# A change to a kernel

A Trainium2 kernel in raw Bass. Each change is traced through the code before it is run; then its result is given, and at the end why.

## The inputs

From the reference program:

~~~python
D_MODEL = 1024
BATCH = 1
SEQ = 256
DEPTH = 1
LRU_WIDTH = 512
LRU_BLOCKS = 8
LRU_BLOCK_DIM = LRU_WIDTH // LRU_BLOCKS
LRU_C = 8.0
CONV_WIDTH = 4
GDN_HEADS = 4
GDN_DK = 128
GDN_DV = 128
GDN_CHUNK = 64
SB_HEADS = 8
SB_DH = 64
SB_BLOCK = 128
GLA_HEADS = 4
GLA_DK = 128
GLA_DV = 128
GLA_GATE_RANK = 16
GLA_TAU = 16.0
GLA_CHUNK = 16
N_BRANCHES = 4
BRANCH_WIDTH = 512
N_EXPERTS = 16
N_GROUPS = 4
EXPERTS_PER_GROUP = N_EXPERTS // N_GROUPS
TOP_K = 2
D_EXPERT = 512
LN_EPS = 1e-5
NORM_EPS = 1e-6
DN_ALPHA = (2 * DEPTH) ** 0.25
DN_BETA = (8 * DEPTH) ** -0.25
IN_SPLITS = (
    LRU_WIDTH,
    3 * GDN_HEADS * GDN_DK,
    GDN_HEADS,
    GDN_HEADS,
    GDN_HEADS * GDN_DV,
    3 * SB_HEADS * SB_DH,
    GLA_HEADS * (2 * GLA_DK + GLA_DV),
    GLA_GATE_RANK,
    GLA_HEADS * GLA_DV,
    N_BRANCHES * D_MODEL,
)
D_IN = sum(IN_SPLITS)
_first_inputs = first_inputs
_narrow_inputs = first_inputs
DEPTH_2 = 2
N_MIXERS = 2
N_LAYERS_A = (DEPTH_2 + 1) // 2
def setup_inputs(seed=0):
    out = dict(first_inputs(seed))
    for name, value in second_inputs(seed + 1).items():
        if name != "x":
            out[name + "_2"] = value
    return out
def setup_inputs(seed=0):
    import zlib
    import numpy as np
    out = dict(_drawn_inputs(seed))
    spreads = {}
    factors = {'ada_b_2': 6.74,
     'pre_norm_2': 7.525,
     'post_norm_2': 8.0,
     'diff_lambda_2': 8.0,
     'diff_subln_2': 8.0}
    for name, (base, spread) in spreads.items():
        noise = np.random.default_rng([zlib.crc32(name.encode()), seed]).standard_normal(out[name].shape)
        drawn = base * np.exp(spread * noise) if base else spread * noise
        out[name] = __import__('jax').numpy.asarray(drawn.astype(out[name].dtype))
    for name, factor in factors.items():
        out[name] = (out[name] * factor).astype(out[name].dtype)
    return out
~~~

## The kernel

This version passes the check below. Parts that the changes do not touch are left out, as marked.

~~~python
import math
from collections import Counter
from contextlib import ExitStack
import numpy as np
import concourse.bass as bass
from concourse import mybir
F32 = mybir.dt.float32
I32 = mybir.dt.int32
F32R = mybir.dt.float32r
ALU = mybir.AluOpType
ACT = mybir.ActivationFunctionType
AX = mybir.AxisListType
S = 256
D = 1024
DT = D // 128
LRU, BRANCH, HEADS = 512, 512, 4
EXPERTS, D_EXPERT = 16, 512
GROUPS, IN_GROUP = 4, 4
TILES = S // 128 + GROUPS - 1
SLOTS = 128 * TILES
RUNS = TILES * IN_GROUP
# ... lines 22 to 30 left out
N_MOD = 9 * D
# ... lines 32 to 123 left out
def weight_loads(A):
# ... lines 125 to 134 left out
    def square(w):
        for r in range(0, D, 256):
# ... lines 137 to 145 left out
    for step, *which in STEPS:
# ... lines 147 to 149 left out
        elif step == "merge" or step == "merge_part" and which[1] == 0:
# ... lines 151 to 153 left out
            if d % 2 == 0:
                cols(w_in, C_MERGE + b * D + d * 128, 256)
# ... lines 156 to 163 left out
    marks = {"moe": len(out), "ada": ada_at, "proj": proj_at, "tail": tail_at}
    out += expert_units()
    for layer in range(2):
        for half in range(2):
            if half:
                mix = "dsa" if layer == 0 else "diff"
                first = marks["attention", layer] = len(out)
# ... lines 171 to 181 left out
            marks[layer, half] = len(out)
# ... lines 183 to 188 left out
    return out, marks
class Line:
    def __init__(self, eng, sem, own):
        self.eng, self.sem, self.own = eng, sem, own
# ... lines 193 to 201 left out
    def see(self, name, k=1):
        self.seen[name] += k
        self.eng.wait_ge(self.sem(name), self.seen[name])
    def mark(self, name, n=1):
        self.sent[name] += n
        self.eng.sem_inc(self.sem(name), n)
def build(nc, A, out):
    ctx = ExitStack()
    sems = {}
    def sem(name):
        if name not in sems:
            sems[name] = ctx.enter_context(nc.semaphore("s_" + name))
        return sems[name]
    def buf(name, *shape, dt=F32, ctx=ctx):
        return ctx.enter_context(nc.sbuf_tensor(name, list(shape), dt))
    loads, marks = weight_loads(A)
    moe = marks["moe"]
    split_no = {}
# ... lines 220 to 225 stand in the diff
    for first in (split_runs[0][0], split_runs[2][0]):
        k = split_no[first]
        split_no[first + 3], split_no[first + 4], split_no[first + 2] = k + 2, k + 3, k + 4
    lo_at = {n: 2 * (k + 1) for n, k in split_no.items()}
    def lo_wait(eng, n, r=0, back=0):
        eng.wait_ge(sem("w_lo"), r * 12 + (lo_at[n] - back))
    def is_wide(n):
        return any(a <= n < a + k and (n - a) % 3 < 2 for a, k in split_runs)
    mod = nc.dram_tensor("modulation", (2, N_MOD), F32, kind="Internal").ap()
    mod_raw = nc.dram_tensor("modulation_raw", (2, N_MOD), F32, kind="Internal").ap()
    def raw_rows(layer, q):
        n = 4 if q < 4 else 2
        return mod_raw[layer][q * 2048:q * 2048 + n * 512].rearrange("(j n) -> j n", n=512), 32 * n
    def quad_ends(layer, k):
        return sum(len(QUAD_UNITS[QUADS[l][j]]) for l, j in DRAINS[:DRAINS.index((layer, k)) + 1])
    with ctx:
        merged = buf("merged", 128, DT, S)
        m0 = ExitStack()
# ... lines 244 to 251 left out
        xs = buf("xs", 128, 2, D)
# ... lines 253 to 257 left out
        rowbc = buf("rowbc", 128, 4, D)
# ... lines 259 to 362 left out
        x_hi, x_lo = x_parts[:, 0, :, :], x_parts[:, 1, :, :]
# ... lines 364 to 373 left out
        own_no = buf("own_no", 128, TILES, ctx=m1)
# ... lines 375 to 377 left out
        to_token = buf("to_token", 128, TILES, S, dt=F32R, ctx=m1)
# ... lines 379 to 381 left out
        y_hi = buf("y_hi", 128, D, dt=F32R, ctx=m1)
        y_lo = buf("y_lo", 128, D, dt=F32R, ctx=m1)
# ... lines 384 to 396 left out
        first = marks["attention", 1]
# ... lines 398 to 403 left out
        h = buf("h", 128, 2, D, ctx=m2)
# ... lines 405 to 415 left out
        oT_d = proj[:, 0, 0:2048].rearrange("p (a b) -> p a b", b=S)
# ... lines 417 to 427 left out
        SUBLAYERS = ("ffn", "sparse", "ffn", "ffn", "differential", "ffn")
        LATE_DOWN = 0, 3
        SPARSE_WIDTHS = [256] * (A_IN // 256) + [A_IN % 256]
        ATTENTION_UNITS = {"sparse": -(-A_IN // 256) + ADA_UNITS - NEXT_ADA + D // 256, "differential": DIFF_IN // 256 + D // 256, "ffn": 0}
        def out_bank(n):
            return 0 if SUBLAYERS[n] == "differential" else 4
# ... lines 434 to 442 left out
        def _(sp):
# ... lines 444 to 446 left out
            for n in range(len(loads)):
# ... lines 448 to 451 left out
                else:
                    used = "wide_used" if is_wide(n) else "ada_used" if n in marks["ada"] else "unit_used"
# ... lines 454 to 460 left out
            for n, load in enumerate(loads):
                if n >= R:
                    sp.wait_ge(sem(after_unit[n - R][0]), after_unit[n - R][1])
                if n == moe:
                    sp.wait_ge(sem("tile_group"), 1)
                    group = [sp.value_load(tile_group[0:1, t:t + 1], min_val=0, max_val=GROUPS - 1) for t in range(TILES)]
# ... lines 467 to 477 left out
        def _(pool):
# ... lines 479 to 571 left out
            g.done(pool.iota(iota_i[:, 0:TILES], [[128, TILES]], 0, channel_multiplier=1))
            g.done(pool.tensor_copy(own_no[:, :], iota_i[:, 0:TILES]))
# ... lines 574 to 579 left out
            def mod_row(layer, k):
                return mod[layer][k * D:k * D + D]
            def load_pre(n):
                layer, sub = n // 3, n % 3
                if n:
                    pool.wait_ge(sem("xt_psum1"), 4 + 2 * n)
                else:
                    pool.wait_ge(sem("x_sorted"), 4 * TILES)
                load(pre_scale, mod_row(layer, 3 * sub + 1).partition_broadcast(128), "pre_here")
                load(pre_rows[:, 1, :], A["pre_norm_2"][layer][sub].partition_broadcast(128), "pre_here")
                g.see("pre_scaled")
                load(pre_shift, mod_row(layer, 3 * sub).partition_broadcast(1), "shift_here")
            load_pre(0)
            for n in range(6):
                layer, sub = n // 3, n % 3
                g.see("post_free")
                load(rowbc[:, 0, :], A["post_norm_2"][layer][sub].partition_broadcast(128), "post_here")
                load(rowbc[:, 1, :], mod_row(layer, 3 * sub + 2).partition_broadcast(128), "post_here")
# ... lines 598 to 606 left out
        def _(pe):
# ... lines 608 to 629 left out
            def turn_normed(n, i):
                if i == 0:
                    pe.wait_ge(sem("shift_here"), 16 * (n + 1))
                    if n == 0:
                        pe.wait_ge(sem("y_added"), 4 * TILES)
                for b in range(2):
                    for k in range(4):
                        c = (4 * b + k) * 128
                        mm(P[:, turn_bank(n) + 2 * i + b, k * 128:k * 128 + 128], pre_shift[:, c:c + 128], ones[0:1, :], start=k == 0, stop=False,
                           skip_group_check=True)
                t.see("turnable")
                for b in range(2):
                    for k in range(4):
                        c = (4 * b + k) * 128
                        x = mm(P[:, turn_bank(n) + 2 * i + b, k * 128:k * 128 + 128], h[:, i, c:c + 128], ident[:, :], start=False,
                               skip_group_check=True)
                    t.tell(x, "xt_psum%d" % b)
# ... lines 647 to 649 left out
            def square_out(lhs, name, turn_first, bank=4, ahead=lambda u: None, parts=None):
                def part(u, w, k, i):
                    for c in range(2):
                        o, q = P[:, bank + 2 * i + c, :], slice(c * 512, c * 512 + 512)
                        if parts:
                            x = mm3(o, lhs(2 * u + k, i), [p[:, k, q] for p in w], start=(u + k == 0), stop=(2 * u + k == 7))
                        else:
                            x = mm(o, lhs(2 * u + k, i), w[:, k, q], start=(u + k == 0), stop=(2 * u + k == 7))
                    return x
                def whole(u):
                    return take().rearrange("p (m n) -> p m n", n=D)
                unit_of = parts or whole
                for u in range(2):
                    ahead(u)
                    w = unit_of(u)
                    for k in range(2):
                        for i in range(2):
                            x = part(u, w, k, i)
                    t.tell(x, "unit_used")
                last = [unit_of(u) for u in (2, 3)] if parts is None else [None, None]
                for u in (2, 3):
                    ahead(u)
                    last[u - 2] = last[u - 2] or unit_of(u)
                    for k in range(2):
                        x = part(u, last[u - 2], k, 0)
                t.tell(x, name)
                for k in range(2):
                    x = part(2, last[0], k, 1)
                t.tell(x, "unit_used")
                part(3, last[1], 0, 1)
                turn_first()
                t.tell(part(3, last[1], 1, 1), name)
# ... lines 682 to 693 left out
            def split_unit(p, rows):
# ... lines 695 to 697 left out
                w = [part.rearrange("p (m n) -> p m n", n=256) for part in (wm_hi[:, p % 2, :], w_lo[:, n % R, :])]
                for k in range(2):
                    bank, r = proj_bank(), slice(k * 128, k * 128 + 128)
                    for d in range(DT):
                        if rows:
                            x = mm3(P[:, bank, 0:256], (xm_hi[:, d, r], xm_lo[:, d, r]), [part[:, d, :] for part in w],
                                    start=d == 0, stop=d == DT - 1)
                        else:
                            x = mm3(P[:, bank, 0:S], [part[:, d, r] for part in w], (xm_hi[:, d, :], xm_lo[:, d, :]),
# ... lines 707 to 909 left out
            def tail_weights(n, wide):
                lo_wait(pe, n)
                j = marks["tail"].index(n)
                return [w.rearrange("p (m n) -> p m n", n=wide) for w in (tail_hi[TAIL_PLACE[j]], w_lo[:, n % R, :])]
            def split_merge(bank, d, g, w):
                g = tail_weights(g, 256)
                for c in range(DT):
                    mm3(P[:, bank, 0:S], [part[:, c, (d % 2) * 128:(d % 2) * 128 + 128] for part in g], (xm_hi[:, c, :], xm_lo[:, c, :]),
# ... lines 918 to 921 left out
                for c in range(4):
                    x = mm3(P[:, bank, S:2 * S], [part[:, c, (d % 4) * 128:(d % 4) * 128 + 128] for part in w],
# ... lines 924 to 984 left out
            def first_mixer():
# ... lines 986 to 993 left out
                def out_rows(k, i):
                    if k == 1:
                        pe.wait_ge(sem("merged"), 4 * DT)
                    return [part[:, k, i * 128:i * 128 + 128] for part in (out_hi, out_lo)]
                square_out(out_rows, "mixer_out", lambda: turn_tile(0, "turnable"), ahead=lambda u: t.see("xm", 2), parts=lambda u: tail_weights(tail_unit(), D))
                fill_ada(5)
            def one_tile(o, i, w, arriving=False):
                r = slice(i * 128, i * 128 + 128)
                for d in range(DT):
                    if arriving and d % 4 == 0:
                        t.see("x_hi" if d else "x_hi0")
                    mm(o, x_hi[:, d, r], w[0][:, d, :], start=d == 0, stop=False)
                    mm(o, x_hi[:, d, r], w[1][:, d, :], start=False, stop=False)
                for d in range(DT):
                    if arriving and d % 4 == 0:
                        t.see("x_lo")
                    x = mm(o, x_lo[:, d, r], w[0][:, d, :], start=False, stop=d == DT - 1)
                return x
            def gate_up(f, w, gate, up, col, read):
                if read is not None:
                    pe.wait_ge(sem("hid"), read)
                for k, src in enumerate((gate, up)):
                    for d in range(DT):
                        x = mm3(P[0:w, f % 2, k * S:k * S + S], [part[:, d, col:col + w] for part in src],
                                (x_hi[:, d, :], x_lo[:, d, :]), start=d == 0, stop=d == DT - 1)
                return x
            def down(f, w, wd, row, ready, start, stop, tiles=(0, 1)):
                pe.wait_ge(sem("hid"), ready)
                for i in tiles:
                    for c in range(2):
                        x = mm3(P[:, 4 + 2 * i + c, :], [part[0:w, f, i * 128:i * 128 + 128] for part in (hid_hi, hid_lo)],
                                [part[0:w, row, c * 512:c * 512 + 512] for part in wd], start=start, stop=stop)
                return x
            def unit_at(n0, j, r, wide=256):
                lo_wait(pe, n0 + j, r)
                return [w[:, (n0 + j) % R, 0:(DT * wide if wide != D else UNIT)].rearrange("p (m n) -> p m n", n=wide)
                        for w in (w_hi, w_lo)]
            def first_tiles(n, n0, h0):
                wide = unit_at(n0, 0, 0), unit_at(n0, 1, 0)
                rows = 2 * (h0 // 22)
                for i in range(2):
                    if h0:
                        pe.wait_ge(sem("hid"), h0 + i - 1)
                    for k, src in enumerate(wide):
                        x = one_tile(P[:, i, k * S:k * S + S], i, src, arriving=k == 0)
                        if i + k == 0:
                            turn_normed(n, 1)
                    x.then_inc(sem("gu"), 1)
                wide = unit_at(n0, 3, 0), unit_at(n0, 4, 0)
# ... lines 1043 to 1050 left out
                wd = unit_at(n0, 2, 0, D)
                down(0, 128, wd, 0, h0 + 1, start=True, stop=False)
                down(1, 128, wd, 1, h0 + 2, start=False, stop=False).then_inc(sem("unit_used"), 1)
                down(2, 128, unit_at(n0, 5, 0, D), 0, h0 + 3, start=False, stop=False)
            def four_tiles(n0, r, h0):
                wide = [None, None]
                for f in range(4):
                    c = f // 2
                    if f % 2 == 0:
                        wide = unit_at(n0, 3 * c, r), unit_at(n0, 3 * c + 1, r)
                    gate_up(f, 128, wide[0], wide[1], (f % 2) * 128, r * 4 + (h0 + f - 1)).then_inc(sem("gu"), 1)
                    if f == 0:
                        wd = unit_at(n0 - R, 5, r, D)
# ... lines 1064 to 1066 left out
                    wd = unit_at(n0, 3 * (g // 2) + 2, r, D)
# ... lines 1068 to 1094 left out
            def slot_columns():
                t.see("sorting")
                for k in range(TILES):
# ... lines 1098 to 1107 left out
            def wide_half(name, s, half, bank):
                w = expert_unit(name, s, half)
                r = slice(s // IN_GROUP % 2 * 128, s // IN_GROUP % 2 * 128 + 128)
                for m in range(4):
                    c = 4 * half + m
                    x = mm3(P[:, bank, :], (x_hi[:, c, r], x_lo[:, c, r]), [part[:, m, :] for part in w],
# ... lines 1114 to 1124 left out
            def down_half(s, half):
# ... lines 1126 to 1128 left out
                for m in range(2):
                    j = 2 * half + m
                    for c in range(2):
                        x = mm3(P[:, 5 + c, :], (hid_hi[:, j, r], hid_lo[:, j, r]), [part[:, 2 * m + c, :] for part in w],
# ... lines 1133 to 1139 left out
            def experts():
# ... lines 1141 to 1154 left out
                for s in range(RUNS + 1):
                    k, e = s // IN_GROUP, s % IN_GROUP
                    gathering = e == 2 and k + 1 < TILES
                    scattering = e == 1 and 0 < k
                    if e == 3 and k + 1 < TILES:
# ... lines 1160 to 1162 left out
                    if s < RUNS:
# ... lines 1164 to 1177 left out
                        if scattering:
                            pe.wait_ge(sem("y_split"), k)
# ... lines 1180 to 1197 left out
                    if s:
                        pe.wait_ge(sem("run_hT"), s)
                        if (s - 1) % IN_GROUP == 0 and s > 1:
                            pe.wait_ge(sem("y_split"), (s - 1) // IN_GROUP)
# ... lines 1202 to 1206 left out
                pe.wait_ge(sem("y_split"), TILES)
                for b in range(4):
                    scatter(TILES - 1, b, b)
                unit[0] += len(expert_at)
            tiles_before = [0]
            def ffn(n):
# ... lines 1213 to 1217 left out
                wide = unit_at(m, 0, 0), unit_at(m, 1, 0)
                gate_up(0, 128, wide[0], wide[1], 0, k0 - 1).then_inc(sem("gu"), 1)
                gate_up(1, 128, wide[0], wide[1], 128, k0).then_inc(sem("gu"), 1)
                held, last = unit_at(m - R, 5, 0, D), unit_at(m, 2, 0, D)
# ... lines 1222 to 1229 left out
            def turns(pieces):
                for k in range(0, len(pieces), 4):
# ... lines 1232 to 1234 left out
                    part = pieces[k:k + 4]
                    for m, src in enumerate(part):
                        x = pe.transpose(P[:, 2 + q % 2, m * 128:m * 128 + 128], src, ident[:, :])
                    t.tell(x, "turn")
            def project(sub, widths, woven={}):
                places = PROJ_PLACES[SUBLAYERS[sub]]
                for n, (u, i) in enumerate(project_order(len(widths))):
                    w, width = unit_at(unit[0], places[u], 0), widths[u]
# ... lines 1243 to 1245 left out
                    if n == 0:
                        turn_normed(sub, 1)
# ... lines 1248 to 1250 left out
            def sparse(sub):
                project(sub, SPARSE_WIDTHS, WOVEN)
# ... lines 1253 to 1281 left out
                units = [(i, hg) for i in range(2) for hg in range(4)]
                def scores(n):
                    i, hg = units[n]
# ... lines 1285 to 1290 left out
                    for k in range(4):
                        hh = 4 * hg + k
# ... lines 1293 to 1298 left out
                for n, (i, hg) in enumerate(units):
# ... lines 1300 to 1320 left out
                square_out(lambda k, i: oT[:, k, i * 128:i * 128 + 128], "out", lambda: turn_normed(sub + 1, 0))
            dup2 = big[:, 0, :].rearrange("p (a b) -> p a b", b=128)
            def differential(sub):
                n0 = unit[0]
                project(sub, [256] * 8)
                values_from = t.sent["proj"]
                def values(n):
                    i, u = n // 4, n % 4
                    pe.wait_ge(sem("proj_out"), values_from + n)
                    w = unit_at(n0, 8 + u, 0)
# ... lines 1331 to 1336 left out
                units = [(i, hg) for i in range(2) for hg in range(4)]
                base_s = t.sent["s_psum"]
                def scores(n):
                    i, hg = units[n]
# ... lines 1341 to 1345 left out
                    for k in range(4):
                        hh, c = 2 * hg + k // 2, k % 2
# ... lines 1348 to 1352 left out
                def head_sums(hg, bank):
                    t.see("squares")
                    t.tell(mm(P[:, bank, :], ones[:, :], sq_o[:, hg * 512:hg * 512 + 512]), "square_sums")
                scores(0)
                scores(1)
                for n, (i, hg) in enumerate(units):
# ... lines 1359 to 1366 left out
                            head_sums(k, k)
                        head_sums(2, 3)
                    t.see("p_ready")
                    for k in range(2):
                        for j in range(i + 1):
                            x = pe.transpose(P[:, 2, (2 * k + j) * 128:(2 * k + j) * 128 + 128],
                                             pr_d[:, k, j * 128:j * 128 + 128], ident[:, :])
                    t.tell(x, "pt")
                    pe.wait_ge(sem("pt_out"), t.sent["pt"])
                    pe.wait_ge(sem("proj_out"), values_from + n + 1)
                    for k in range(2):
                        hh = 2 * hg + k
                        for j in range(i + 1):
                            x = mm(P[:, 4 + hh // 2, (hh % 2) * S + i * 128:(hh % 2) * S + i * 128 + 128],
                                   proj[:, j, 2048 + hh * 128:2048 + hh * 128 + 128], pT_d[:, 2 * k + j, :],
                                   start=j == 0, stop=j == i)
                    t.tell(x, "o_psum")
                unit[0] += 4
# ... lines 1385 to 1392 stand in the diff
            for n, kind in enumerate(SUBLAYERS):
                if n == 0 or SUBLAYERS[n - 1] == "ffn":
                    turn_normed(n, 0)
                {"ffn": ffn, "sparse": sparse, "differential": differential}[kind](n)
        @block.scalar
        def _(act):
            a = Line(act, sem, "act")
            def f(o, i, fn, name=None, **kw):
                a.done(act.activation(o, i, fn, **kw), name)
            def rsqrt(o, i, scale, eps, name=None):
                f(o, i, ACT.Ln, scale=scale, bias=eps)
                f(o, o, ACT.Exp, name, scale=-0.5)
            def take_xT(sub=None):
                a.see("xt_psum1", 2)
                bank = 4 if sub else 6
                for c in range(4, 8):
                    name = "xt_act" if c == 7 else None
                    src = P[:, bank:bank + 2, (c - 4) * 128:(c - 3) * 128]
                    dst = xT[:, c, :].rearrange("p (i s) -> p i s", i=2)
                    if sub is None:
                        f(dst, src, ACT.Copy, name)
                    else:
                        f(dst, src, ACT.Identity, name, scale=cols[:, V_LN_G + c:V_LN_G + c + 1], bias=cols[:, V_LN_B + c:V_LN_B + c + 1])
            def columns(n, i):
                a.see("xt_psum1")
                f(x_hi[:, 4:8, i * 128:i * 128 + 128], P[:, turn_bank(n) + 1 + 2 * i, :].rearrange("p (c s) -> p c s", s=128), ACT.Copy, "x_hi")
            def high(n0, js, r=0):
                for j in js:
                    if n0 + j in split_no:
                        slot, half = (n0 + j) % R, UNIT // 2
                        act.wait_ge(sem("unit%d" % slot), r * 16 + 16 * ((n0 + j) // R + 1))
                        for c in (0, half):
                            act.activation(w_hi[:, slot, c:c + half], ring[:, slot, c:c + half],
                                           ACT.Copy).then_inc(sem("w_hi"), 1)
            def out_tile(dst, fn=ACT.Copy, scale=1.0, width=S, used=None):
# ... lines 1428 to 1437 left out
            def a_cols():
# ... lines 1439 to 1441 left out
                f(wsm_parts[:, 0, :, 0:32].rearrange("p d (e n) -> p d e n", e=2), wsm[:, :, 8:24].unsqueeze(2).to_broadcast([128, DT, 2, 16]), ACT.Copy)
                f(wsm_parts[:, 0, :, 32:40], wsm[:, :, 0:8], ACT.Copy, "xm_hi")
            def ada_drain(layer, k):
# ... lines 1445 to 1449 left out
                f(ada_row[0:p, :], P[0:p, BANKS[layer][k], :], ACT.Copy, "ada_out")
# ... lines 1451 to 1458 left out
            def a_small():
                a.see("small_psum")
                f(lrT[:, :], P[0:16, 3, 0:S], ACT.Copy)
                f(tmpm[32:40, :], P[32:40, 3, 0:S], ACT.Copy, "beta_rows")
# ... lines 1463 to 1469 left out
            def high_proj(p):
                n = marks["proj"][p]
                act.wait_ge(sem("unit%d" % (n % R)), 16 * (n // R + 1))
                for c in (0, UNIT // 2):
                    act.activation(wm_hi[:, p % 2, c:c + UNIT // 2], ring[:, n % R, c:c + UNIT // 2], ACT.Copy).then_inc(sem("w_hi"), 1)
# ... lines 1475 to 1517 left out
            def a_c_z(hp):
# ... lines 1519 to 1522 left out
                f(c_zs[:, hp % 2, :, :], P[:, 2:4, 0:384], ACT.Copy, "c_act")
# ... lines 1524 to 1529 left out
            def a_c_out(hp):
                a.see("c_o")
                f(yT[2][:, hp, :], P[:, 6, 0:S], ACT.Copy, "y2")
# ... lines 1533 to 1554 left out
            def a_b_nat():
                a.see("b_nat")
                f(b_X[:, :, :], P[:, 6:8, :], ACT.Copy, "branch_act")
            def a_b_y(lv, half):
                a.see("b_Yp")
                f(b_Y[:, 4 * half:4 * half + 4, :], P[:, 2 + half, :].rearrange("p (h s) -> p h s", s=128), ACT.Copy, "b_Y")
            def a_b_uw():
                a.see("b_uw")
                f(b_u[:, :, :], P[:, 2:4, :], ACT.Copy)
                f(b_wT[:, :, :], P[:, 4:6, :], ACT.Copy, "branch_act")
# ... lines 1565 to 1574 left out
            def a_tail_hi(j):
                n, hi = marks["tail"][j], tail_hi[TAIL_PLACE[j]]
                act.wait_ge(sem("unit%d" % (n % R)), 16 * (n // R + 1))
                for c in (0, UNIT // 2):
                    act.activation(hi[:, c:c + UNIT // 2], ring[:, n % R, c:c + UNIT // 2], ACT.Copy).then_inc(sem("w_hi"), 1)
            def a_y_parts():
                act.wait_ge(sem("y1"), 1)
                f(y_parts[:, 0, :, :], yT[1][:, :, :], ACT.Copy, "xm_hi")
            def a_out_parts(d):
                act.wait_ge(sem("merged"), TAIL + d + 1)
                f(out_hi[:, d, :], merged[:, d, :], ACT.Copy, "xm_hi")
# ... lines 1586 to 1599 left out
            def silus(n0, tiles=range(4), r=0, h0=0, after=AFTER):
                for k in tiles:
# ... lines 1602 to 1607 left out
                    high(n0, after[k], r)
            tiles, unit = [0], [moe]
            def high_at(n):
                act.wait_ge(sem("unit%d" % (n % R)), 16 * (n // R + 1))
                for c in (0, UNIT // 2):
                    act.activation(w_hi[:, n % R, c:c + UNIT // 2], ring[:, n % R, c:c + UNIT // 2], ACT.Copy).then_inc(sem("w_hi"), 1)
            def sorted_rows(k, q, bank):
                a.see("x_sorted")
                r = slice(k % 2 * 128, k % 2 * 128 + 128)
                f(x_parts[:, :, 2 * q:2 * q + 2, r], P[:, bank, :].rearrange("p (h c s) -> p h c s", h=2, s=128), ACT.Copy, "x_taken")
            def y_high(k):
# ... lines 1619 to 1621 left out
                for c in range(2):
                    f(y_hi[:, c * 512:c * 512 + 512], P[:, 5 + c, :], ACT.Copy, "run_hi")
            def a_experts():
# ... lines 1625 to 1629 left out
                for i in range(2):
                    f(rows_hi[:, i, :, :], xs[:, i, :].rearrange("p (f c) -> p c f", c=DT), ACT.Copy, "rows_hi")
# ... lines 1632 to 1638 left out
                for s in range(RUNS + 1):
                    k, e = s // IN_GROUP, s % IN_GROUP
                    gathering = e == 2 and k + 1 < TILES
                    if s:
# ... lines 1643 to 1648 left out
                        f(hid_hi[:, :, r], P[:, 4, :].rearrange("p (j s) -> p j s", s=128), ACT.Copy, "run_hi")
# ... lines 1650 to 1675 left out
                high(unit[0], (0, 1))
                y_high(TILES - 1)
# ... lines 1678 to 1684 left out
            def row_squares(i):
                a.see("row")
                f(acc[:, i, :], xs[:, i, :], ACT.Square, accum_out=st[:, 8 + i:9 + i])
                f(st[:, 8 + i:9 + i], st[:, 8 + i:9 + i], ACT.Sqrt, "row_rs", scale=1 / D, bias=eps_ln[:, 1:2])
            def out_squares(n, i):
# ... lines 1690 to 1693 left out
                f(acc[:, i, 0:512], P[:, out_bank(n) + 2 * i, :], ACT.Square, "row_rs", accum_out=one)
                f(one, one, ACT.Identity, scale=1 / D, bias=eps_ln[:, 1:2])
                a.see("row")
                f(acc[:, i, 512:D], P[:, out_bank(n) + 1 + 2 * i, :], ACT.Square, accum_out=two)
                f(st[:, 16 + i:17 + i], two, ACT.Sqrt, "row_rs", scale=1 / D, bias=one)
# ... lines 1699 to 1716 left out
            def project_out(sub, k):
                widths = project_widths[SUBLAYERS[sub]]
                u, i = project_order(len(widths))[k]
                out_tile(proj[:, i, u * 256:u * 256 + widths[u]], width=widths[u], used=k in (2, 3) or k > 4 and k % 2 == 1)
            def a_ffn(n):
# ... lines 1722 to 1725 left out
                f(hid_hi[:, 0:2, :].rearrange("p a b -> p (a b)"), P[:, 2, :], ACT.Copy, "hid_first")
# ... lines 1727 to 1732 left out
            def turned(dsts):
                for dst in dsts:
# ... lines 1735 to 1737 left out
                    f(dst, P[:, 2 + k % 2, 0:n * 128].rearrange("p (a b) -> p a b", b=128), ACT.Copy, "turned")
# ... lines 1739 to 1744 left out
            def a_project(sub):
                units = len(project_widths[SUBLAYERS[sub]])
                places = PROJ_PLACES[SUBLAYERS[sub]]
                ahead = 2 if SUBLAYERS[sub] == "sparse" else 3
                high(unit[0], (places[2],))
                for k in range(2 * units):
                    if ahead == 3 and k % 2 == 0:
                        high(unit[0], (places[k // 2 + 3],))
                    if k:
                        project_out(sub, k)
                    if ahead == 2 and k % 2 == 0 and 3 <= k // 2 + 2 < units:
                        high(unit[0], (places[k // 2 + 2],))
            def a_sparse(n):
# ... lines 1758 to 1777 left out
                softmax_exps(0, 0, bigs)
                for n in range(8):
                    i, hg = n // 4, n % 4
                    if n < 7:
                        softmax_exps(n + 1, (n + 1) // 4, bigs)
                    if n in (2, 4):
                        ada_drain(1, 1 + n // 2)
                    for j in range(i + 1):
                        a.see("pt")
                        f(pT[:, j, :, :], P[:, 2 + a.sent["pt_out"] % 2, :].rearrange("p (a b) -> p a b", b=128), ACT.Copy, "pt_out")
                    a.see("o_psum")
                    f(oT[:, 2 * hg:2 * hg + 2, i * 128:i * 128 + 128],
                      P[:, 4 + n % 2, 0:S].rearrange("p (a b) -> p a b", b=128), ACT.Copy, "o_out")
                ada_drain(1, 4)
                high(unit[0] + ATTENTION_UNITS["sparse"], range(3))
            def values_out(n):
                i, u = n // 4, n % 4
                a.see("proj")
# ... lines 1796 to 1801 stand in the diff
                high(unit[0], (11,))
                a.see("lam_in")
                f(st[:, 56:58], st[:, 56:58], ACT.Exp, "lam_exp")
                for i in range(2):
                    r = slice(i * 128, i * 128 + 128)
                    turned([qT_d[:, 0:4, r], qT_d[:, 4:8, r], kT_d[:, 0:4, r], kT_d[:, 4:8, r]])
                def head_roots(hg, fn):
                    o = sq_o[:, hg * 512:hg * 512 + 512]
                    if fn == ACT.Ln:
                        a.see("square_sums")
                        bank = (0, 1, 3, 4)[hg]
                        f(o, P[:, bank, :], ACT.Ln, scale=1 / 128, bias=eps_ln[:, 1:2])
                    else:
                        f(o, o, ACT.Exp, "o_rs", scale=-0.5)
                softmax_exps(0, 0, bigs_d)
                for n in range(8):
                    i, hg = n // 4, n % 4
                    if n < 7:
                        softmax_exps(n + 1, (n + 1) // 4, bigs_d)
                        values_out(n + 1)
                    else:
                        for k in range(3):
                            head_roots(k, ACT.Ln)
                    a.see("pt")
                    src = P[:, 2, :].rearrange("p (k j b) -> p k j b", k=2, j=2)
                    f(pT_d.rearrange("p (k j) b -> p k j b", j=2)[:, :, 0:i + 1, :], src[:, :, 0:i + 1, :], ACT.Copy, "pt_out")
                    if n == 7:
                        for k in range(3):
                            head_roots(k, ACT.Exp)
# ... lines 1831 to 1838 stand in the diff
            take_xT()
            f(xm_hi[:, 4:8, :], xT[:, 4:8, :], ACT.Copy, "xm_hi")
            for step, *which in STEPS:
                if step in act_steps:
                    act_steps[step](*which)
            layer_norm_rs(2)
            a_experts()
            for n, kind in enumerate(SUBLAYERS):
                {"ffn": a_ffn, "sparse": a_sparse, "differential": a_differential}[kind](n)
                unit[0] += ATTENTION_UNITS[kind]
                turnover(n, kind)
        @block.vector
        def _(dve):
            v = Line(dve, sem, "dve")
            def tt(o, x, y, op, name=None):
                v.done(dve.tensor_tensor(o, x, y, op), name)
            def ts(o, x, s1, s2=None, op0=ALU.mult, op1=None, name=None):
                v.done(dve.tensor_scalar(o, x, s1, s2, op0, op1) if s2 is not None else
# ... lines 1857 to 1867 left out
            def take_xT(sub=None):
                v.see("xt_psum0", 2)
                bank = 2 if sub else 4
                for c in range(4):
# ... lines 1872 to 1874 left out
                    if sub is None:
# ... lines 1876 to 1878 left out
            def columns(n, i):
# ... lines 1880 to 1882 left out
                copy(x_hi[:, 0:4, r], p[0], "x_hi0")
                tt(x_lo[:, 0:4, r], p[0], x_hi[:, 0:4, r].bitcast(F32), ALU.subtract, "x_lo")
                v.see("x_hi")
                tt(x_lo[:, 4:8, r], p[1], x_hi[:, 4:8, r].bitcast(F32), ALU.subtract, "x_lo")
            def low(n0, js, r=0):
                for j in js:
                    n = n0 + j
                    if n in split_no:
                        slot, half = n % R, UNIT // 2
                        for q, c in enumerate((0, half)):
                            dve.wait_ge(sem("w_hi"), r * 12 + (2 * split_no[n] + q + 1))
                            dve.tensor_tensor(w_lo[:, slot, c:c + half], ring[:, slot, c:c + half],
                                              w_hi[:, slot, c:c + half].bitcast(F32), ALU.subtract).then_inc(sem("w_lo"), 1)
            def rope_angles():
# ... lines 1897 to 1909 left out
                for c in range(2):
# ... lines 1911 to 1913 left out
                    ts(k, k, magic, None, ALU.subtract)
# ... lines 1915 to 1920 left out
            def v_cols():
# ... lines 1922 to 1925 left out
                tt(lo, wsm[:, :, 8:24].unsqueeze(2).to_broadcast([128, DT, 2, 16]), hi.bitcast(F32), ALU.subtract)
                tt(wsm_parts[:, 1, :, 32:40], wsm[:, :, 0:8], wsm_parts[:, 0, :, 32:40].bitcast(F32), ALU.subtract, "xm")
# ... lines 1928 to 1957 left out
            def low_proj(p):
                n = marks["proj"][p]
                for q, c in enumerate((0, UNIT // 2)):
                    dve.wait_ge(sem("w_hi"), 2 * split_no[n] + q + 1)
                    dve.tensor_tensor(w_lo[:, n % R, c:c + UNIT // 2], ring[:, n % R, c:c + UNIT // 2],
                                      wm_hi[:, p % 2, c:c + UNIT // 2].bitcast(F32), ALU.subtract).then_inc(sem("w_lo"), 1)
# ... lines 1964 to 2010 left out
            def v_d_gate():
# ... lines 2012 to 2023 left out
                tt(d_kd[:, :, :].rearrange("p h (c k) -> p (h c) k", k=16), B4[:, :, 15:16].to_broadcast([128, 64, 16]), B4, ALU.subtract, "branch_dve")
# ... lines 2025 to 2060 left out
            def v_b_decay():
# ... lines 2062 to 2066 left out
                tt(b_dm[:, :, :], P[:, 2:4, :].rearrange("p i (h s) -> p (i h) s", s=128), along(small[:, 72:80], 128), ALU.subtract)
                ts(b_dm[:, :, :], b_dm[:, :, :], 0.0, None, ALU.min, name="b_dif")
                tt(small[:, 80:88], small[:, 80:88], small[:, 72:80], ALU.subtract, "b_st")
# ... lines 2070 to 2074 left out
            def v_b_kk():
# ... lines 2076 to 2079 left out
                tt(b_XT[:, :, :], over(ident[:, :], 8), b_XT[:, :, :], ALU.subtract, "b_dve")
# ... lines 2081 to 2099 left out
            def v_b_xy(lv, half):
                u = slice(4 * half, 4 * half + 4)
                v.see("b_XY")
                if lv < 5:
                    tt(b_X[:, u, :], b_X[:, u, :], P[:, 4 + half, :].rearrange("p (h s) -> p h s", s=128), ALU.subtract, "b_dve")
                tt(b_XT[:, u, :], b_XT[:, u, :], P[:, 6 + half, :].rearrange("p (h s) -> p h s", s=128), ALU.subtract,
# ... lines 2106 to 2111 left out
            def v_b_w(c):
# ... lines 2113 to 2118 left out
                tt(b_vn[r, :, :], b_u[r, 4 * i:4 * i + 4, :], P[r, 2, :].rearrange("p (h s) -> p h s", s=128), ALU.subtract, "b_dve")
# ... lines 2120 to 2148 left out
            def v_tail_lo(j):
                n, hi = marks["tail"][j], tail_hi[TAIL_PLACE[j]]
                for q, c in enumerate((0, UNIT // 2)):
                    dve.wait_ge(sem("w_hi"), 2 * split_no[n] + q + 1)
                    dve.tensor_tensor(w_lo[:, n % R, c:c + UNIT // 2], ring[:, n % R, c:c + UNIT // 2],
                                      hi[:, c:c + UNIT // 2].bitcast(F32), ALU.subtract).then_inc(sem("w_lo"), 1)
            def v_y_parts():
                v.see("xm_hi")
                tt(y_parts[:, 1, :, :], yT[1][:, :, :], y_parts[:, 0, :, :].bitcast(F32), ALU.subtract, "xm")
            def v_out_parts(d):
                v.see("xm_hi")
                tt(out_lo[:, d, :], merged[:, d, :], out_hi[:, d, :].bitcast(F32), ALU.subtract, "xm")
# ... lines 2161 to 2174 left out
            def row_scale(i, src, name=None):
                v.see("row_rs")
                recip(st[:, 4 + i:5 + i], st[:, 4 + i:5 + i])
                ts(xs[:, i, :], src[:, i, :], st[:, 2 * i:2 * i + 1], st[:, 4 + i:5 + i], ALU.subtract, ALU.mult, name)
            def route():
# ... lines 2180 to 2212 left out
                past = srt[:, 28:28 + 4 * TILES].rearrange("p (k g) -> p k g", g=4)
                tt(past, along(slot_no[:, 0:TILES], 4), over(ends, TILES), ALU.is_ge)
                v.done(dve.tensor_reduce(srt[:, 48:48 + TILES], past, AX.X, ALU.add))
                ts(srt[:, 48:48 + TILES], srt[:, 48:48 + TILES], float(GROUPS - 1), None, ALU.min)
                copy(tile_group[:, 0:TILES], srt[:, 48:48 + TILES], "tile_group")
                tt(base, ends, c, ALU.subtract)
# ... lines 2219 to 2225 left out
                for i in range(2):
                    tt(rows_lo[:, i, :, :], xs[:, i, :].rearrange("p (f c) -> p c f", c=DT), rows_hi[:, i, :, :].bitcast(F32), ALU.subtract,
# ... lines 2228 to 2240 left out
            def hidden(k, r, h0, done=0):
                n = 2 * (h0 + k)
                for part in (hid_hi, hid_lo) if done else ():
                    ts(part[0:done, k, :], ones256[0:done, :], 0.0)
# ... lines 2245 to 2250 left out
                dve.tensor_tensor(hid_lo[done:128, k, :], x, hi.bitcast(F32), ALU.subtract).then_inc(sem("hid"), 1)
# ... lines 2252 to 2254 left out
            def low_at(n):
                for q, c in enumerate((0, UNIT // 2)):
                    dve.wait_ge(sem("w_hi"), 2 * split_no[n] + q + 1)
                    dve.tensor_tensor(w_lo[:, n % R, c:c + UNIT // 2], ring[:, n % R, c:c + UNIT // 2],
                                      w_hi[:, n % R, c:c + UNIT // 2].bitcast(F32), ALU.subtract).then_inc(sem("w_lo"), 1)
            def y_low(k):
                v.see("run_hi", 2)
                for c in range(2):
                    tt(y_lo[:, c * 512:c * 512 + 512], P[:, 5 + c, :], y_hi[:, c * 512:c * 512 + 512].bitcast(F32), ALU.subtract,
                       "y_split" if c else None)
# ... lines 2265 to 2269 left out
            def v_experts():
# ... lines 2271 to 2284 left out
                for k in range(TILES):
                    ts(to_token[:, k, :], P[:, 4, 0:S], own_no[:, k:k + 1], None, ALU.is_equal,
                       name="slots_read" if k == TILES - 1 else None)
                for s in range(RUNS + 1):
                    k, e = s // IN_GROUP, s % IN_GROUP
                    scattering = e == 1 and 0 < k < TILES
                    if s:
                        if scattering:
                            y_low(k - 1)
                        v.see("run_hi")
                        r = slice((s - 1) % 2 * 128, (s - 1) % 2 * 128 + 128)
                        tt(hid_lo[:, :, r], P[:, 4, :].rearrange("p (j s) -> p j s", s=128), hid_hi[:, :, r].bitcast(F32),
                           ALU.subtract, "run_hT")
# ... lines 2298 to 2331 left out
                low(unit[0], (0, 1))
                y_low(TILES - 1)
# ... lines 2334 to 2358 left out
            def out_rows(n, i):
                v.see("out")
                tt(h[:, i, 512:D], P[:, out_bank(n) + 1 + 2 * i, :], rowbc[:, 1, 512:D], ALU.mult, "row")
                v.see("row_rs")
                tt(h[:, i, 0:512], P[:, out_bank(n) + 2 * i, :], rowbc[:, 1, 0:512], ALU.mult)
# ... lines 2364 to 2387 left out
            def v_ffn(n):
                h0, n0 = tiles[0], unit[0]
                for i in range(2):
                    dve.wait_ge(sem("silu"), h0 + i + 1)
                    tt(hid[:, i, :], silu[:, i, :], P[:, i, S:2 * S], ALU.mult, "hid_rows")
                    low(n0, FIRST_AFTER[n in LATE_DOWN][i])
                v.see("hid_first")
                dve.sem_inc(sem("hid_part"), 4)
                dve.tensor_tensor(hid_lo[:, 0:2, :].rearrange("p a b -> p (a b)"), P[:, 2, :],
                                  hid_hi[:, 0:2, :].rearrange("p a b -> p (a b)").bitcast(F32), ALU.subtract).then_inc(sem("hid"), 2)
                for k in (2, 3):
                    hidden(k, 0, h0)
                    low(n0, AFTER[k])
# ... lines 2401 to 2403 left out
                with dve.Fori(0, 4) as r:
                    for k in range(4):
                        hidden(k, r, h0 + 4)
                        low(n0 + 6, AFTER[k], r)
                if n < 5:
                    in_gain(n + 1)
                for k in range(2):
                    hidden(k, 0, h0 + 20, 0 if k else FF_DONE)
                    low(n0 + 30, LAST_AFTER[k])
                tiles[0] += 22
                unit[0] += 3 * FF_GROUPS
            def apply_rope(i, c0, heads):
# ... lines 2416 to 2423 left out
                tt(x1, w[0], w[1], ALU.subtract)
# ... lines 2425 to 2458 left out
            def v_sparse(sub):
                low(unit[0], PROJ_PLACES["sparse"][2:])
# ... lines 2461 to 2474 left out
                out_gain(sub, "sparse")
                in_gain(sub + 1)
# ... lines 2477 to 2494 left out
                for n in range(8):
                    i, hg = n // 4, n % 4
# ... lines 2497 to 2508 left out
                low(unit[0] + ATTENTION_UNITS["sparse"], range(3))
# ... lines 2510 to 2512 left out
            def v_differential(sub):
                low(unit[0], range(2, 10))
# ... lines 2515 to 2518 left out
                low(unit[0], (10, 11))
# ... lines 2520 to 2524 left out
                tt(st[:, 58:59], st[:, 56:57], st[:, 57:58], ALU.subtract)
                ts(st[:, 58:59], st[:, 58:59], LAM_INIT, None, ALU.add)
                out_gain(sub, "differential")
                in_gain(sub + 1)
                v.done(dve.memset(hid[:, 0, 0:128], 0.0))
                copy(hid[:, 0, 128:256], causal_neg[:, :])
                ts(st[:, 59:60], cols[:, V_SUB:V_SUB + 1], 1.0 - LAM_INIT)
                mask = hid[:, 0, 128:256], hid[:, 0, :]
                masked_rows(0, 0, mask[0], bigs_d)
                for n in range(8):
                    i, hg = n // 4, n % 4
                    kw = 128 * (i + 1)
                    if n < 7:
                        masked_rows(n + 1, (n + 1) // 4, mask[(n + 1) // 4], bigs_d)
                    big_n, c = row_parts(n, bigs_d)
                    ts(st[:, c + 1:c + 4:2], st[:, c + 1:c + 4:2], st[:, 58:59])
                    for k in range(2):
                        ts(big_n[:, 2 * k + 1, 0:kw], big_n[:, 2 * k + 1, 0:kw], st[:, c + 1 + 2 * k:c + 2 + 2 * k])
                    if n >= 1:
                        dve.wait_ge(sem("pt"), pt_count(8) + n)
# ... lines 2545 to 2554 stand in the diff
            copy(xm_hi[:, 0:4, :], xT[:, 0:4, :])
            tt(xm_lo[:, 0:4, :], xT[:, 0:4, :], xm_hi[:, 0:4, :].bitcast(F32), ALU.subtract)
            v.see("xm_hi")
            tt(xm_lo[:, 4:8, :], xT[:, 4:8, :], xm_hi[:, 4:8, :].bitcast(F32), ALU.subtract, "xm")
            for step, *which in STEPS:
                if step in dve_steps:
                    dve_steps[step](*which)
            for i in range(2):
                v.see("mixer_out")
                if i:
                    v.mark("unit_used")
                else:
                    dve.wait_ge(sem("ln_here"), 80)
                stt(xs[:, i, :], xs[:, i, :], 2 * DN_ALPHA, two_banks(4 + 2 * i), ALU.mult, ALU.add)
                row_stats(i, xs)
                row_scale(i, xs, "turnable")
            dve.wait_ge(sem("ln_here"), 80)
# ... lines 2572 to 2577 left out
def kernel(**inputs):
# ... lines 2579 to 2586 left out
    out = nc.dram_tensor("out", (1, S, D), F32, kind="ExternalOutput").ap()
    build(nc, aps, out)
    return run_bass_kernel_spmd(nc, [arrays], core_ids=[0]).results[0]["out"]
~~~

## The check

Each version is built for the chip and then run in the instruction-level simulator with its race detector on. The run must end, and the outputs must be finite and agree with the reference within bounds. A version can fail by a data race, a semaphore race, a deadlock, NaN or inf, wrong values, a read of memory that it has not written, or a refusal by the build. The simulator fills memory that was never written with NaN and refuses most reads of bytes that still belong to an earlier tile. The race detector takes semaphore waits and drains, with what follows from them, as order. Queue order serves between TensorE's matmuls and transposes, except in the row-tile case below; on another engine it does not order a compute instruction's write after an earlier compute instruction's read, whatever the distance. It also counts as data races, when nothing orders them, two engines on one PSUM bank and 32-partition quadrant, reads included; two matmuls from different row tiles of one tiling mode into one bank and quadrant; and two Pool instructions in which different Q7 cores both read or both write the same 16 partitions, the cores being counted from each operand's start partition. A wait on an engine's compute instruction covers its earlier compute instructions. Most reads of SBUF or PSUM bytes last written under another tensor's name are refused, padding included.

## Change 1, to the kernel above

~~~diff
--- before.py
+++ after.py
@@ -220,6 +220,7 @@
     expert_at = {u: moe + k for k, u in enumerate(expert_units())}
     split_runs = [(marks[l, h], 3 * FF_GROUPS) for l in range(2) for h in range(2)]
     attention_units = {marks["attention", l] + k for l, kind in enumerate(("sparse", "differential")) for k in PROJ_PLACES[kind]}
+    attention_units |= {marks["attention", 1] + 12 + k for k in range(4)}
     for n in range(len(loads)):
         if n in marks["proj"][WHOLE:] or n in marks["tail"] or n in attention_units or any(a <= n < a + k for a, k in [(moe, len(expert_at))] + split_runs):
             split_no[n] = len(split_no)
@@ -1385,8 +1386,13 @@
                 def ahead(u):
                     if u == 1:
                         head_sums(3, 4)
-                    t.see("o_normed")
-                square_out(lambda k, i: oT_d[:, k, i * 128:i * 128 + 128], "out", lambda: turn_normed(sub + 1, 0), out_bank(sub), ahead)
+                    pe.wait_ge(sem("y_split"), TILES + u + 1)
+                def out_unit(u):
+                    w = unit_at(unit[0], 0, 0, D)
+                    unit[0] += 1
+                    return w
+                square_out(lambda k, i: [part[:, k, i * 128:i * 128 + 128] for part in (x_hi, x_lo)], "out", lambda: turn_normed(sub + 1, 0),
+                           out_bank(sub), ahead, out_unit)
             t.see("consts")
             first_mixer()
             experts()
@@ -1796,6 +1802,9 @@
                 f(proj[:, i, 2048 + u * 256:2304 + u * 256], P[:, 3 if n else 7, 0:256], ACT.Copy, "proj_out")
                 if i:
                     a.mark("unit_used")
+            def high_heads(hg):
+                a.see("o_normed")
+                f(x_hi[:, 2 * hg:2 * hg + 2, :], oT_d[:, 2 * hg:2 * hg + 2, :], ACT.Copy, "run_hi")
             def a_differential(n):
                 a_project(n)
                 values_out(0)
@@ -1831,8 +1840,15 @@
                     a.see("o_psum")
                     if i:
                         f(sq_o[:, hg * 512:hg * 512 + 512], P[:, 4 + hg, :], ACT.Square, "squares")
+                    if n == 6:
+                        high(unit[0], (12,))
+                for hg in range(3):
+                    high_heads(hg)
+                high(unit[0], (13, 14))
                 head_roots(3, ACT.Ln)
                 head_roots(3, ACT.Exp)
+                high_heads(3)
+                high(unit[0], (15,))
                 high(unit[0] + ATTENTION_UNITS["differential"], range(3))
             a.see("consts")
             table(ACT.Copy)
@@ -2545,10 +2561,25 @@
                     for k in range(2):
                         stt(pr_d[:, k, 0:kw], big_n[:, 2 * k, 0:kw], st[:, c + 2 * k:c + 2 * k + 1], big_n[:, 2 * k + 1, 0:kw],
                             ALU.mult, ALU.subtract, "p_ready" if k else None)
-                for hg in range(4):
+                low(unit[0], (12,))
+                def normed(hg):
                     v.see("o_rs")
                     stt(oT_d[:, 2 * hg:2 * hg + 2, :].rearrange("p a b -> p (a b)"), sq_o[:, hg * 512:hg * 512 + 512], st[:, 59:60],
                         P[:, 4 + hg, :], ALU.mult, ALU.mult, "o_normed")
+                def low_heads(hg):
+                    v.see("run_hi")
+                    tt(x_lo[:, 2 * hg:2 * hg + 2, :], oT_d[:, 2 * hg:2 * hg + 2, :], x_hi[:, 2 * hg:2 * hg + 2, :].bitcast(F32), ALU.subtract, "y_split")
+                normed(0)
+                normed(1)
+                low_heads(0)
+                normed(2)
+                low_heads(1)
+                low(unit[0], (13,))
+                low_heads(2)
+                low(unit[0], (14,))
+                normed(3)
+                low_heads(3)
+                low(unit[0], (15,))
                 low(unit[0] + ATTENTION_UNITS["differential"], range(3))
             v.see("consts")
             take_xT()
~~~

### Trace

1. Hunks in order.
   - Hunk 1 adds units `marks["attention", 1] + 12..15` to `attention_units`. They gain `split_no` and `lo_at` entries, and every later split unit moves up by 4.
   - Hunk 2 is on TensorE. `ahead(u)` waits `y_split >= TILES+u+1` in place of `o_normed`. The new `out_unit` calls `unit_at(..., D)`, and the left operand becomes `(x_hi, x_lo)`. PSUM banks 0-3 receive the product and bank 4 still takes `head_sums(3, 4)`.
   - Hunk 3 adds `high_heads` on ScalarE, from `oT_d` to `x_hi`, telling `run_hi`.
   - Hunk 4 adds `high` of 12, of 13 and 14, and of 15, plus four `high_heads`.
   - Hunk 5 is on VectorE: `normed`, `low_heads` (writing `x_lo`, telling `y_split`), and `low` of 12 to 15.

2. Do `w_hi` and `w_lo` counts follow `split_no`? Let n0 be the first attention unit. `a_project` makes `places[2]`, then `places[k//2+3]` for even k from 0 to 14, so places 3 to 10. Then comes `high(unit[0], (11,))`. The new order is 12 (at n == 6), 13, 14, 15, then `range(3)` past 16. VectorE has `range(2, 10)`, (10, 11), 12, 13, 14, 15, then three. Both are ascending. The swap of `first+2..4` applies only to the starts of runs 0 and 2, and the new units lie between runs 2 and 3. `low` waits `2*split_no+q+1`, which matches two increments per unit. The counts agree.

3. Which unit does TensorE take? `project` covers 8 units, and `unit[0] += 4` after the loop covers the values at `n0 + 8 + u`. The first `out_unit` should therefore use n0+12, provided `project` advances by 8; that line is left out. `ATTENTION_UNITS` is `DIFF_IN // 256 + D // 256`, with 4 for the output units. In `square_out`, `parts` is given, so `last` starts as `[None, None]`. `unit_of` is called once each for u = 0, 1, 2, 3, giving 12, 13, 14, 15. On ScalarE and VectorE `unit[0]` is still n0 inside the sublayer, so (12,) names the same unit.

4. Shapes. `unit_at` with `wide == D` takes `0:UNIT` and views it as `(m n)` with n = 1024, and `part` uses `p[:, k, q]` with k in 0, 1 and q of 512 columns. The left operand is `[128, 128]` at head 2u+k, from 0 to 7, inside DT = 8. `start=(u + k == 0)` holds only at u = 0, k = 0, and `stop` only at u = 3, k = 1. `first_mixer` passes pairs through the same branch. A 512-column fp32 output fills one bank. `x_lo` is formed as `oT_d - x_hi`, with the F32R operand bitcast, so it is an ordinary SBUF operation. The declared dtype of `proj` is left out.

5. Is a ring or `w_hi` slot overwritten early? `R` is left out; `n0 - R` with `5` in loops of six units points to 6. Unit 12 then takes unit 6's slot. The SP load waits on `after_unit[n - R]`, and ScalarE's `high` waits on `unit%d`, so it follows the last matmul on unit 6. Unit 14 follows unit 8. Unit 8 is marked by `values_out(4)`, and unit 11 by `values_out(7)`, issued at n = 6 before `high(12)`.
   Next, unit 18 reuses slot 12. Its load needs the `unit_used` told after u = 0, which follows `lo_wait` of unit 12 and so both raw-ring readers. The same chain holds for 13 and 14. Unit 15's mark comes after `out`, in left-out code that the diff leaves alone.

6. Counters of the reused semaphores. `y_low` sends one `y_split` per tile: k-1 for k = 1..TILES-1 plus the final one, TILES in all, matching `wait_ge(sem("y_split"), TILES)`. The new waits TILES+1..TILES+4 meet `low_heads(0..3)`. For `run_hi`, each tile has two sends in `y_high` and two sees in `y_low`, and each run has one send and one see. VectorE's printed seen count therefore equals the total sent, and the next see takes `high_heads(0)`. The left-out lines could hold another sender, but none is printed.

7. Cycle search.
   - ScalarE at n = 7 sends three `o_rs`, then `high_heads(0)` sees `o_normed` 1.
   - VectorE does `low(12)`, `normed(0)`, `normed(1)`, `low_heads(0)`, `normed(2)`, `low_heads(1)`, `low(13)`, `low_heads(2)`, `low(14)`, needing only `o_rs` 1..3, `run_hi` 1..3, `high(12)` and `high(13, 14)`. All of these come before ScalarE waits for the last `square_sums`.
   - TensorE at u = 0 needs `y_split` TILES+1 and unit 12. At u = 1 it issues `head_sums(3, 4)` before waiting TILES+2.
   - ScalarE then makes root 3, VectorE runs `normed(3)`, ScalarE's `high_heads(3)` follows, then `low_heads(3)`, and 15 on both.
   - The following `high` of unit 18 needs unit 12 used, told after u = 0. `turnable` comes after VectorE's `low` of 16 to 18, and none of those needs the last tile.
   No circle appears.

8. Could `x_hi` still be in use when `high_heads(0)` writes it? Projection and the values read it on TensorE. The write follows `o_normed` 1, hence `o_rs`, hence `square_sums`, which TensorE sends after all values matmuls. The check lets that wait cover earlier TensorE work. `x_lo` is written after `run_hi`, so it has the same cover.

9. Is it overwritten too early afterwards? `turn_first` runs `turn_normed(5, 0)` before the final `part(3, last[1], 1, 1)`. `columns(5, 0)` may then write `x_hi[:, 4:8, 0:128]` while that matmul reads head 7, columns 128:256. These bytes are disjoint, and reads of columns 0:128 precede the told transposes. `columns(5, 1)` needs `turn_normed(5, 1)`, queued after that matmul. VectorE's reads in `low_heads` precede `y_split` TILES+4, waited on in `ahead(3)`.

10. PSUM. Bank 4 is read by `normed(0)` before `y_split` TILES+1, so `head_sums(3, 4)` is clear of it. Banks 0, 1 and 3 are read by the three `Ln` calls and bank 2 by the `pT_d` copy, all before the first `Exp` sends `o_rs`. The output matmuls follow that. `normed(2)` and `normed(3)` read banks 6 and 7, untouched by TensorE then. Before `turn_normed(5, 0)`, `ahead(3)` still implies `normed(3)` and the last `Ln` of bank 4.

11. Does any scratch lie in the weight slots? Lines 398 to 403, 405 to 415 and 417 to 427 are left out, including those after `first = marks["attention", 1]`. If `sq_o` or the transposed queries were views of the slots of units 12 or 13, the new `high` could overwrite them. `high(12)` at n = 6 stands after `softmax_exps(7)`, so all scores have been read by then. For `sq_o` and `high(13)` the printed lines do not decide, and nothing printed shows such a view.

12. Values. The three-product split of both operands replaces a direct product and keeps the high-low and low-high terms, as the other split matmuls here do. Nothing printed loses one of these terms.

13. Weighing. Counts, slot reuse, bank order and the cross-engine chain all close on printed lines. The riskiest new access is ScalarE's overwrite of `x_hi` together with its reuse by `columns(5, 0)`. It is closed by the `square_sums` chain on one side and by the disjoint column halves on the other. The residual doubt is the unseen placement of scratch buffers. The forecast is a pass.

Verdict before the run: it passes the check (chance of passing: 77 in 100).

### Result

The version passed the check. It also gave the right result on a Trainium2 chip.

## Why change 1 passed

A near version deadlocked:

~~~text
DeadlockException: Deadlock detected!
simulate(): machine quiescent with 9 timeline(s) still parked — deadlock:
  Core 0: DVE waits for ACT, ACT waits for PE, PE waits for DVE.
  The program has branches, so an instruction said to be still to come may never run.
  Core 0: DVE is stuck at I-16677 (TensorTensor, kernel.py:1868): s_run_hi (Sem244) is 30 and must be >= 31. ACT I-13084 (Activation, kernel.py:1407) would add 1, but comes 4 instructions after I-13079, where ACT is stuck; 3 more instructions would add to it.
[cut]
~~~

From that version to this one:

~~~diff
--- before.py
+++ after.py
@@ -1803,4 +1803,7 @@
                 if i:
                     a.mark("unit_used")
+            def high_heads(hg):
+                a.see("o_normed")
+                f(x_hi[:, 2 * hg:2 * hg + 2, :], oT_d[:, 2 * hg:2 * hg + 2, :], ACT.Copy, "run_hi")
             def a_differential(n):
                 a_project(n)
@@ -1840,12 +1843,11 @@
                     if n == 6:
                         high(unit[0], (12,))
+                for hg in range(3):
+                    high_heads(hg)
+                high(unit[0], (13, 14))
                 head_roots(3, ACT.Ln)
                 head_roots(3, ACT.Exp)
-                for hg in range(4):
-                    a.see("o_normed")
-                    f(x_hi[:, 2 * hg:2 * hg + 2, :], oT_d[:, 2 * hg:2 * hg + 2, :], ACT.Copy, "run_hi")
-                    if hg == 1:
-                        high(unit[0], (13,))
-                high(unit[0], (14, 15))
+                high_heads(3)
+                high(unit[0], (15,))
                 high(unit[0] + ATTENTION_UNITS["differential"], range(3))
             a.see("consts")
@@ -2565,13 +2567,18 @@
                     stt(oT_d[:, 2 * hg:2 * hg + 2, :].rearrange("p a b -> p (a b)"), sq_o[:, hg * 512:hg * 512 + 512], st[:, 59:60],
                         P[:, 4 + hg, :], ALU.mult, ALU.mult, "o_normed")
-                normed(0)
-                for hg in range(4):
-                    if hg < 3:
-                        normed(hg + 1)
+                def low_heads(hg):
                     v.see("run_hi")
                     tt(x_lo[:, 2 * hg:2 * hg + 2, :], oT_d[:, 2 * hg:2 * hg + 2, :], x_hi[:, 2 * hg:2 * hg + 2, :].bitcast(F32), ALU.subtract, "y_split")
-                    if hg == 1:
-                        low(unit[0], (13,))
-                low(unit[0], (14, 15))
+                normed(0)
+                normed(1)
+                low_heads(0)
+                normed(2)
+                low_heads(1)
+                low(unit[0], (13,))
+                low_heads(2)
+                low(unit[0], (14,))
+                normed(3)
+                low_heads(3)
+                low(unit[0], (15,))
                 low(unit[0] + ATTENTION_UNITS["differential"], range(3))
             v.see("consts")
~~~

The tightest place is a ring of three engines. TensorE's `ahead(0)` waits `y_split >= TILES + 1`. VectorE sends that only in `low_heads(0)`, after `v.see("run_hi")`. ScalarE supplies it in `high_heads(0)`. TensorE issues `head_sums(3, 4)` only in `ahead(1)`, behind `ahead(0)`, and `head_roots(3, ACT.Ln)` waits for its `square_sums`.

This version keeps the ring open by running `for hg in range(3): high_heads(hg)` before `head_roots(3, ACT.Ln)`. Those three need only the `o_normed` of `normed(0)` to `normed(2)`, which rest on the three earlier roots.

The near version ran `head_roots(3, ...)` first and all four head copies after it. Its message reports DVE waiting for ACT, ACT for PE and PE for DVE, with `s_run_hi` at 30 and 31 needed. The count fits: TILES = 5 and RUNS = 20 give 20 + 2·5 = 30 earlier increments, so the 31st is head pair 0's copy. That ScalarE is parked at the last `Ln`, and TensorE at `ahead(0)`, is likely: the printed message gives ScalarE's stuck instruction only as a number, I-13079, and does not show TensorE's. The rule comes from the code: an engine's later increment cannot satisfy a wait that its own earlier blocked instruction depends on.

The simulator pass alone says nothing of the chip, but a separate chip run gave the right result.

The trace in hindsight. Step 7 decided it: it traced `y_split`, `run_hi`, `square_sums` and `o_rs` through all three engines and placed the three `high_heads` before root 3. 

Step 6 left open another `run_hi` sender; the near message's 30 = 20 + 10 settles that none adds a net count. Step 3 rested on the left-out `project`, and step 8 on left-out TensorE lines for "after all values matmuls". ScalarE's own `values_out(7)`, before the first `Ln`, closes that from printed code. Step 5 took 6 for the unseen `R`. Step 11's doubt about scratch views in weight slots rested on left-out lines; the passing run shows no harm from it, without showing the layout.

To carry over. When a handoff is split across engines by head and one engine's queue also holds the last head's reduction, list each queue in order and check that the first heads' increments stand before any wait whose producer sits behind the consumer of those increments.
